# A change to a kernel

A Trainium2 kernel in raw Bass. Each change is traced through the code before it is run; then its result is given, and at the end why.

## The inputs

From the reference program:

~~~python
D_MODEL = 1024
BATCH = 1
SEQ = 1024
DEPTH = 1
N_MIXERS = 2
N_HYENA_LAYERS = (DEPTH + N_MIXERS - 1) // N_MIXERS
N_NA_LAYERS = DEPTH // N_MIXERS
GRID_W = 64
RMS_EPS = 1e-6
HY_SHORT_CONV = 3
HY_EMB_DIM = 33
HY_N_BANDS = (HY_EMB_DIM - 1) // 2
HY_FILTER_WIDTH = 64
HY_FAST_DECAY_PCT = 0.3
HY_SLOW_DECAY_PCT = 1.5
HY_DECAY_TARGET = 1e-2
NA_HEADS = 16
NA_HEAD_DIM = D_MODEL // NA_HEADS
NA_KH = 8
NA_KW = 16
FFN_HIDDEN = -(-8 * D_MODEL // (3 * 256)) * 256
CTX_LEN = 256
GLA_HEADS = 4
GLA_DK = 128
GLA_DV = 256
GLA_KW = GLA_HEADS * GLA_DK
GLA_VW = GLA_HEADS * GLA_DV
GATE_RANK = 16
GATE_NORM = 16.0
CHUNK = 64
ROPE_BASE = 10000.0
POOL_WINDOWS = (2, 4, 8, 16)
POOL_GROUPS = 4
POOL_W = D_MODEL
POOL_GW = POOL_W // POOL_GROUPS
EPS = 1e-6
IN_SPLITS = (GLA_KW, GLA_KW, GLA_VW, GLA_VW, GATE_RANK, GATE_RANK, POOL_W, POOL_W, D_MODEL, D_MODEL)
D_IN = 2 * GLA_KW + 2 * GLA_VW + 2 * GATE_RANK + 2 * POOL_W + 2 * D_MODEL
_drawn_inputs = setup_inputs
def setup_inputs(seed=0):
    out = dict(first_inputs(seed))
    for name, value in second_inputs(seed + 1).items():
        if name != "x":
            out[name + "_2"] = value
    return out
def setup_inputs(seed=0):
    import zlib
    import numpy as np
    out = dict(_drawn_inputs(seed))
    spreads = {}
    factors = {'norm_mix': 2.866,
     'norm_ffn': 10.955,
     'norm_final': 7.892,
     'hy_b_in': 3.208,
     'hy_conv_b': 3.071,
     'hy_f_b1': 8.0,
     'hy_f_b2': 8.0,
     'hy_f_b3': 8.0,
     'hy_f_freq': 8.0,
     'hy_decay': 3.054,
     'b_mod_2': 4.713,
     'hy_b_out': 8.0,
     'ctx_2': 3.375,
     'gla_norm_g_2': 5.334,
     'pool_scale_2': 5.01}
    for name, (base, spread) in spreads.items():
        noise = np.random.default_rng([zlib.crc32(name.encode()), seed]).standard_normal(out[name].shape)
        drawn = base * np.exp(spread * noise) if base else spread * noise
        out[name] = __import__('jax').numpy.asarray(drawn.astype(out[name].dtype))
    for name, factor in factors.items():
        out[name] = (out[name] * factor).astype(out[name].dtype)
    return out
~~~

## The kernel

This version passes the check below. Parts that the changes do not touch are left out, as marked.

~~~python
from contextlib import ExitStack
import numpy as np
import concourse.bass as bass
from concourse import mybir
F32 = mybir.dt.float32
F32R = mybir.dt.float32r
ACT = mybir.ActivationFunctionType
ALU = mybir.AluOpType
ds = bass.ds
P = 128
D = 1024
T = 1024
KT = D // P
# ... lines 14 to 24 left out
HALF = N1 // 2
# ... lines 26 to 41 left out
NVEC = _c
# ... lines 43 to 58 left out
SFWD = [("panel", 0), ("norm",), ("turn", 0), ("turn", 1)]
for _i in range(PAIRS):
    SFWD += [("dft", _i, 0), ("dft", _i, 1)]
    if _i < PAIRS - 2:
        SFWD += [("panel", _i + 1), ("turn", _i + 2)]
SFWD.append(("panel", PAIRS - 1))
X0_SFWD = 8
def sfwd_aux(*job):
    return len([j for j in SFWD[:SFWD.index(job)] if j[0] != "panel"]) + 1
ZPANELS = range(4, 16)
def tap_values_of(n):
    return range(2 * (n - 5), 2 * (n - 4)) if 5 <= n < 13 else ()
def tap_spreads_of(n):
    return range(2 * (n - 6), 2 * (n - 5)) if 6 <= n < 14 else ()
ZTAP = []
for _n in ZPANELS:
# ... lines 75 to 82 stand in the diff
UPS[-1] = [("up2", 1), ("up2b", FPARTS[-1] // 2 - 1)]
for _p, _ups in enumerate(UPS):
    for _u, (_name, _trips) in enumerate(_ups):
        PHASES += [(_name, 4 * _trips, 4 * _trips)]
        if len(_ups) > 1:
            PHASES += [(("normc", "normcb")[_u], 1, 0)]
    PHASES += [(f"down{_p}", 8, 8)]
# ... lines 90 to 95 left out
PHASES += [("normf", 1, 0), ("lr", 1, 0), ("norm3", 1, 0), ("lrx", 1, 1), ("heads", HJ * HEADS, HP * HEADS), ("mixa", 8, 8),
# ... lines 97 to 99 left out
for _name, _jobs, _pan in PHASES:
# ... lines 101 to 109 left out
AUX = {"norm1": 1, "mlp0": 1, "mlp1": 1, "mlp2": 1, "ztap": 2 * N2, "sfwd": len(SFWD) - X0_SFWD, "inv": len(INV), "norm2": 1,
       "normf": 1, "normc": 1, "lr": 1, "heads": HA * HEADS, "pool": 8, "norm4": 1}
for _name, _, _ in PHASES:
# ... lines 113 to 120 left out
    def wait(self, but=0):
# ... lines 122 to 130 left out
def program(nc, d, out):
    ctx = ExitStack()
    with ctx:
# ... lines 134 to 144 left out
        RH = o_wl + 8192
        RA = RH + 65536
        RX = RA + 65536
# ... lines 148 to 150 left out
        vec = at("vec", [P, NVEC], o_vec)
# ... lines 152 to 156 left out
        nv, nr, nq = (at(f"n{x}", [P, 16], o_small + 352 + 64 * k) for k, x in enumerate("vrq"))
# ... lines 158 to 160 left out
        wraw = at("wraw", [P, 2, 8, P], o_raw)
        whi = at("whi", [P, 2, 8, P], o_wh, F32R)
        wlo = at("wlo", [P, 2, 8, P], o_wl, F32R)
        H = at("H", [P, 2, KT, T], RH, F32R)
        A = at("A", [P, 2, KT, T], RA, F32R)
        X = at("X", [P, KT, T], RX)
        TT = [at(f"T{i}", [P, T], RT + 4 * K * i) for i in range(4)]
# ... lines 168 to 238 left out
        ps = [ctx.enter_context(nc.psum_tensor(f"ps{s}", [P, 2 * 512], F32)) for s in range(4)]
# ... lines 240 to 248 left out
        const_in, vec_in, feat_in, filt_in = (sem(f"{x}_in") for x in ("const", "vec", "feat", "filt"))
        x_in = [sem(f"x_in{k}") for k in range(4)]
        raw_in = [sem("raw_in0"), sem("raw_in1")]
        hi_made, split_made = sem("hi_made"), sem("split_made")
        panel_done, aux_done = sem("panel_done"), sem("aux_done")
# ... lines 254 to 256 left out
        def slot(phase, u):
            return (J0[phase] + u) % 4
        def turn(phase, u, i=0, per=0):
# ... lines 260 to 288 left out
        n1, n2 = NormSems("mix", tiles=False), NormSems("ffn", tiles=False)
# ... lines 290 to 319 left out
        x_spilled, rot_in, cx_in = sem("x_spilled"), sem("rot_in"), sem("cx_in")
# ... lines 321 to 340 left out
        def vcol(name, j=0):
            return vec[:, ds(VEC[name] + j, 1)]
# ... lines 343 to 470 left out
        def heads_act(act, h, ch):
# ... lines 472 to 492 left out
            act.wait_ge(panel_done, h * HP + (N0["heads"] + 1))
# ... lines 494 to 506 left out
            act.wait_ge(split_made, h * HP + V_PANEL)
            act.wait_ge(raw_in[V_PANEL % 2], h * (HP // 2 * 16) + (V_PANEL // 2 + 1) * 16)
            steady(act)
            A_(whi[:, V_PANEL % 2, :, :], wraw[:, V_PANEL % 2, :, :], ACT.Copy).then_inc(hi_made, 1)
            act.wait_ge(panel_done, h * HP + (N0["heads"] + 2))
            copied(5, KC[:, :], p(5)[:, 0:TC])
            act.wait_ge(dif_made, h * 4 + 1)
            A_(TT[1][:, :], TT[0][:, :], ACT.Exp, scale=inv).then_inc(exp_made, 1)
            A_(TT[2][:, :], TT[0][:, :], ACT.Exp, scale=-inv).then_inc(exp_made, 1)
            act.wait_ge(exp_made, h * 5 + 2)
            act.wait_ge(dif_made, h * 4 + 2)
            A_(TT[0][:, :], TT[3][:, :], ACT.Exp, scale=inv).then_inc(exp_made, 1)
            act.wait_ge(exp_made, h * 5 + 3)
            A_(TT[3][:, :], TT[3][:, :], ACT.Exp, scale=-inv).then_inc(exp_made, 1)
            act.wait_ge(dif_made, h * 4 + 3)
            A_(KDC[:, :, :], KDC[:, :, :], ACT.Exp, scale=-inv).then_inc(exp_made, 1)
            swap(1, KTt)
            act.wait_ge(dif_made, h * 4 + 4)
            for dr in range(2):
                mid, end = ((CH // 2 - 1, CH - 1), (CH // 2, 0))[dr]
                A_(col[dr][:, 10:18], BB[dr][:, mid::CH], ACT.Exp, scale=inv).then_inc(colexp, 1)
                A_(col[dr][:, 20:28], BB[dr][:, end::CH], ACT.Exp, scale=inv).then_inc(colexp, 1)
                A_(col[dr][:, 28:30], BBC[:, dr, end::CH], ACT.Exp, scale=inv).then_inc(colexp, 1)
                A_(col[dr][:, 30:40], dcol[dr][:, :], ACT.Exp, scale=inv).then_inc(colexp, 1)
# ... lines 531 to 535 left out
            act.wait_ge(panel_done, h * HP + (N0["heads"] + 4))
# ... lines 537 to 543 left out
            for u, dr, chunks in STATE_JOBS:
                act.wait_ge(aux_done, aux_at(h, u - 4))
                for c in chunks:
                    i_ = A_(SR[dr][:, c + (1, -1)[dr], :], p(u)[:, (c % 4) * DV:(c % 4 + 1) * DV], ACT.Copy,
                            scale=col[dr][:, 30 + c:31 + c])
                i_.then_inc(evac[slot("heads", u)], 1)
            for e in range(2):
                act.wait_ge(panel_done, h * HP + (N0["heads"] + 5 + e))
# ... lines 552 to 558 left out
            def gate_a(e):
                u = 25 + 2 * e
                act.wait_ge(panel_done, h * HP + (N0["heads"] + 7 + e))
# ... lines 562 to 568 left out
            A_(nr[:, 0:8], nr[:, 0:8], ACT.Exp, scale=-0.5).then_inc(o_r0, 1)
# ... lines 570 to 572 left out
        def heads_dve(dve, h, ch):
# ... lines 574 to 584 left out
            V_.tensor_scalar(TT[1][:, :], p(0)[:, :], vcol("b_gf", h), 0.0, ALU.add, ALU.min).then_inc(ev(0), 1)
# ... lines 586 to 591 left out
            V_.tensor_scalar(TT[3][:, :], p(1)[:, :], vcol("b_gb", h), 0.0, ALU.add, ALU.min).then_inc(ev(1), 1)
# ... lines 593 to 704 left out
            v, r, q = nv[:, 0:8], nr[:, 0:8], nq[:, 0:8]
# ... lines 706 to 712 left out
            for e in range(2):
                dve.wait_ge(ev(23 + e), evac_at(h, 23 + e))
                i_ = V_.scalar_tensor_tensor(out=OE[e][:, :], in0=OE[e][:, :],
                                             scalar=vec[:, VEC["gla_g"] + e:VEC["gla_g"] + e + 1],
# ... lines 717 to 725 left out
        @block.sync
        def _(sp):
            for t, n in ((feat, "feat"), (fw1, "fw1")):
                sp.dma_start(t[:, :], d[n]).then_inc(feat_in, 16)
# ... lines 730 to 739 stand in the diff
            for t, n in ((fw2, "fw2"), (fw3, "fw3")):
                sp.dma_start(t[:, :], d[n]).then_inc(filt_in, 16)
            def panels(lo, hi):
                assert lo >= 2 and (hi - lo) % 2 == 0
                with sp.Fori(0, (hi - lo) // 2) as i:
                    for u in range(2):
                        n = lo + u + i * 2
                        sp.wait_ge(split_made, n - 1)
# ... lines 748 to 755 left out
            sp.wait_ge(n1.lo, KT)
            sp.wait_ge(n1.acc, KT + 2)
# ... lines 758 to 768 left out
            sp.wait_ge(split_made, 5)
# ... lines 770 to 793 left out
            for n in ZPANELS:
                sp.wait_ge(split_made, n + 2)
                panel(n + 3, (n + 3) % 2)
                for m in tap_spreads_of(n):
                    o = ztap_job("spread", m)
                    sp.wait_ge(evac[slot("ztap", o)], turn("ztap", o) + 1)
# ... lines 800 to 805 left out
            sp.wait_ge(split_made, N0["sfwd"] + 2)
            panel(N0["sfwd"] + 3, (N0["sfwd"] + 3) % 2)
            for m in range(N2):
                o = sfwd_job("dft", m // 2, m % 2)
                sp.wait_ge(evac[slot("sfwd", o)], turn("sfwd", o) + 1)
                sp.dma_start(s1[:, m:m + 1, :], sa[m % 4][:, :].unsqueeze(1)).then_inc(sa_out(m)[0], 16)
                if m % 2 and m < 8:
                    n = N0["sfwd"] + 4 + m // 2
                    sp.wait_ge(split_made, n - 1)
                    panel(n, n % 2)
                if m == 11:
                    for u in range(2):
                        sp.wait_ge(g1_out[u], 16 * (N2 // 2))
                    sp.wait_ge(aux_done, A0["sfwd"] + sfwd_aux("norm"))
# ... lines 820 to 822 left out
                    sp.wait_ge(split_made, N0["wout"])
# ... lines 824 to 829 left out
            sp.wait_ge(aux_done, A0["sfwd"] + sfwd_aux("dft", PAIRS - 1, 1))
# ... lines 831 to 833 left out
            sp.wait_ge(panel_done, N0["wout"])
# ... lines 835 to 848 left out
            sp.dma_start(X[:, :, :], xv).then_inc(xr_in, 16)
            panels(N0["wout"] + 2, N0["second"] + 1)
            sp.wait_ge(panel_done, N0["wout"] + 8)
# ... lines 852 to 861 left out
            def mixed_panels(lo, hi):
                for n in range(lo, hi):
                    for f in loads.get(n, ()):
                        modp(f)
                    sp.wait_ge(split_made, n - 1)
# ... lines 867 to 870 left out
            sp.wait_ge(panel_done, N0["down0"] + 8)
            conditions()
            modp(12)
            modp(13)
# ... lines 875 to 880 stand in the diff
            sp.dma_start(wup_h[:, :], d["wup"][:, 0:DK]).then_inc(wup_in, 16)
            n = N0["lrx"]
            for q in range(2):
                sp.wait_ge(split_made, n + q - 1)
                panel(n + q, (n + q) % 2)
            sp.wait_ge(panel_done, n)
# ... lines 887 to 896 left out
            for u in range(HP):
                sp.wait_ge(split_made, n + u - 1)
                panel(n + u, (n + u) % 2)
                if u == 2:
                    sp.wait_ge(nf1.h, KT)
                    sp.dma_start(xsv, X[:, :, :]).then_inc(x_spilled, 16)
# ... lines 903 to 905 left out
            with sp.Fori(1, HEADS - 1) as h:
                for u in range(HP):
                    sp.wait_ge(split_made, h * HP + (n + u - 1))
# ... lines 909 to 913 left out
            sp.wait_ge(split_made, n - 1)
            panel(n, n % 2)
            sp.wait_ge(aux_done, aux_at(HEADS, 0))
            sp.wait_ge(on_out[0], 16 * 4)
            sp.wait_ge(on_out[1], 16 * 4)
            for q in range(4):
                sp.dma_start(TT[q][:, :], ond[O_ORDER[q], :, :]).then_inc(on_in[q], 16)
# ... lines 921 to 932 stand in the diff
                    pool.wait_ge(panel_done, i * 2 + s - 1)
                    steady(pool)
                    if not (quick and s == 0):
                        nc.gpsimd.tensor_copy(whi[:, s, :, :], wraw[:, s, :, :]).then_inc(hi_made, 1)
                    pool.wait_ge(hi_made, i * 2 + s + 1)
                    nc.gpsimd.tensor_tensor(wlo[:, s, :, :], wraw[:, s, :, :], whi[:, s, :, :].bitcast(F32),
                                            ALU.subtract).then_inc(split_made, 1)
# ... lines 940 to 954 left out
            if NSPLIT % 2:
                n = NSPLIT - 1
                pool.wait_ge(raw_in[0], (n // 2 + 1) * 16)
                pool.wait_ge(panel_done, n - 1)
                nc.gpsimd.tensor_copy(whi[:, 0, :, :], wraw[:, 0, :, :]).then_inc(hi_made, 1)
                pool.wait_ge(hi_made, n + 1)
                nc.gpsimd.tensor_tensor(wlo[:, 0, :, :], wraw[:, 0, :, :], whi[:, 0, :, :].bitcast(F32), ALU.subtract
                                        ).then_inc(split_made, 1)
        @block.tensor
        def _(pe):
            mm = nc.tensor.matmul
            def free(phase, u, i=0, per=0):
                q = turn(phase, u, i, per)
                if not (isinstance(q, int) and q == 0):
                    pe.wait_ge(evac[slot(phase, u)], q)
            def panel_mm(p, ws, act, width, nk, ready=None, order=range(KT), part=range(KT)):
                last = None
                step = min(512, width)
                for q, k in enumerate(order[:nk]):
                    if q not in part:
                        continue
                    if ready is not None:
                        pe.wait_ge(ready[0], ready[1] + q + 1)
                    for w, a in ((whi, 0), (whi, 1), (wlo, 0)):
                        for c in range(width // step):
                            last = mm(p[:, c * step:(c + 1) * step], w[:, ws, k, :],
                                      operand(act, a, k, c * step, step),
start=(q == 0 and w is whi and a == 0), stop=(q == nk - 1 and w is wlo))
                return last
            def panel_jobs(phase, trips, act, nk=8, ready=None, per=4, order=range(KT)):
                n0 = N0[phase]
                with pe.Fori(0, trips) as i:
                    for u in range(per):
                        pe.wait_ge(split_made, i * per + (n0 + u + 1))
                        free(phase, u, i, per)
                        panel_mm(ps[slot(phase, u)], (n0 + u) % 2, act, T, nk, ready, order).then_inc(panel_done, 1)
            def norm_sums(phase, *accs, width=T):
                free(phase, 0)
                j = 0
                for acc, n, full in accs:
                    pe.wait_ge(n.acc, full)
                    for c in range(width // P):
                        last = mm(ps[slot(phase, 0)][:, j:j + 1], acc[:, c * P:(c + 1) * P], ones[:, 0:1],
# ... lines 998 to 1000 left out
            def norm_spread(phase, n, r, width=T):
                pe.wait_ge(n.r, 1)
                for c in range(width // P):
                    last = mm(ps[slot(phase, 0)][:, c * P:(c + 1) * P], r[:, c:c + 1].to_broadcast([P, P]), ident,
                              start=True, stop=True)
                last.then_inc(n.rb, 1)
            def mlp(phase, u, w, src, ready):
                free(phase, u)
                pe.wait_ge(*ready)
                for c in range(2):
                    last = mm(ps[slot(phase, u)][:, c * 512:(c + 1) * 512], w[:, :], src[:, c * 512:(c + 1) * 512],
# ... lines 1012 to 1032 stand in the diff
                for c in range(2):
                    for r in range(2):
                        w = slice(HALF * r, HALF * r + HALF)
                        last = mm(ps[slot("ztap", o)][HALF * c:HALF * c + HALF, r * 512:(r + 1) * 512], hb[w, m, :],
                                  wtap[w, c * 512:(c + 1) * 512], start=True, stop=True)
                last.then_inc(aux_done, 1)
            def tap_spread(m):
                o, v = ztap_job("spread", m), ztap_job("value", m)
                free("ztap", o)
                pe.wait_ge(evac[slot("ztap", v)], turn("ztap", v) + 1)
                for r in range(2):
                    for c in range(2):
                        w = slice(HALF * c, HALF * c + HALF)
                        last = mm(ps[slot("ztap", o)][:, c * 512:(c + 1) * 512],
# ... lines 1047 to 1050 left out
            for o, (kind, j) in enumerate(ZTAP):
                if kind == "panel":
                    pe.wait_ge(split_made, j + 1)
                    free("ztap", o)
                    panel_mm(ps[slot("ztap", o)], j % 2, H, T, 8).then_inc(panel_done, 1)
# ... lines 1056 to 1059 left out
            def turned(i):
                o = sfwd_job("turn", i)
                free("sfwd", o)
                pe.wait_ge(sn_made, i + 1)
                for e in range(KT):
                    last = nc.tensor.transpose(ps[slot("sfwd", o)][:, e * P:(e + 1) * P],
                                               sn[i % 2][:, e, :, :].rearrange("p u a -> p (u a)"), ident)
                last.then_inc(aux_done, 1)
            def forward(i):
                o = sfwd_job("turn", i)
                pe.wait_ge(evac[slot("sfwd", o)], turn("sfwd", o) + 1)
# ... lines 1071 to 1093 left out
            for kind, *j in SFWD:
                if kind == "panel":
                    n = N0["sfwd"] + j[0]
                    o = sfwd_job("panel", j[0])
                    pe.wait_ge(split_made, n + 1)
                    free("sfwd", o)
                    panel_mm(ps[slot("sfwd", o)], n % 2, H, T, 8).then_inc(panel_done, 1)
# ... lines 1101 to 1106 left out
            def sfwd_free(s):
                for u in range(len(SFWD) - 4, len(SFWD)):
                    if slot("sfwd", u) == s:
                        pe.wait_ge(evac[s], turn("sfwd", u) + 1)
# ... lines 1111 to 1195 left out
            pe.wait_ge(split_made, N0["lrx"] + 1)
# ... lines 1197 to 1199 left out
            panel_mm(ps[slot("lr", 0)], ws, HC, TC, 8).then_inc(aux_done, 1)
# ... lines 1201 to 1204 left out
            panel_mm(ps[slot("lrx", 0)], ws, H, T, 8, (n3.lo, 0)).then_inc(panel_done, 1)
# ... lines 1206 to 1210 left out
            for g in range(4):
                for u in range(4):
                    n = N0["pool"] + 4 * g + u
                    pe.wait_ge(split_made, n + 1)
                    free("pool", 6 * g + u)
                    panel_mm(ps[slot("pool", 6 * g + u)], n % 2, H, T, 8).then_inc(panel_done, 1)
                pe.wait_ge(pool_in, 32 * (g + 1))
                for m in range(2):
                    free("pool", 6 * g + 4 + m)
# ... lines 1220 to 1226 left out
            panel_jobs("gb", 2, H)
            panel_jobs("mixb", 2, A, ready=(pb_lo, 0))
            panel_jobs("wout2", 2, H, ready=(m_lo, 0))
            norm_sums("norm4", (TT[2], n4, KT + 2))
            norm_spread("norm4", n4, nr)
        @block.scalar
        def _(act):
# ... lines 1234 to 1238 left out
            def rsqrt(n, w=8, v=nv, r=nr):
                act.wait_ge(n.var, 1)
                ch.link(A_(r[:, 0:w], v[:, 0:w], ACT.Ln))
                A_(r[:, 0:w], r[:, 0:w], ACT.Exp, scale=-0.5).then_inc(n.r0, 1)
            def norm_hi(n, hi, shift, ring=TT):
                for k in range(KT):
                    act.wait_ge(n.h, k + 1)
                    A_(hi(k), ring[k % 2][:, :], ACT.Identity, bias=shift(k)).then_inc(n.hi, 1)
            def h_hi(k):
                return H[:, 0, k, :]
# ... lines 1249 to 1257 stand in the diff
                act.wait_ge(arg_made, l + 1)
                if l:
                    act.wait_ge(aux_done, A0["mlp1"] + 1)
                A_(fh[:, :], fu[:, :], ACT.Sin).then_inc(sin_made, 1)
            def middle(done, count, n, t, f):
                act.wait_ge(done, count)
                steady(act)
                A_(t[:, :], zp[:, 1:T + 1], ACT.Identity, scale=vcol("cw1", f), bias=vcol("cb", f)).then_inc(c_made, 1)
            def first_z(phase, n, f):
                middle(evac[slot(phase, 0)], turn(phase, 0) + 1, n, (ca, cb_)[n % 2], f)
            sine(0)
            act.wait_ge(n1.rb, 1)
            A_(R1[:, :], ps[slot("norm1", 0)][:, :], ACT.Copy).then_inc(evac[slot("norm1", 0)], 1)
# ... lines 1271 to 1282 stand in the diff
                    act.wait_ge(tabs_made, m - 3)
                for r in range(2):
                    i_ = A_(tap[m % 4][:, r * 512:(r + 1) * 512], dec[:, r * 512:(r + 1) * 512], ACT.Exp,
                            scale=tcol[:, r, 0, m:m + 1], bias=tcol[:, r, 1, m:m + 1])
                i_.then_inc(decay_made, 1)
            def tap_abs(m):
                o = ztap_job("value", m)
                act.wait_ge(evac[slot("ztap", o)], turn("ztap", o) + 1)
# ... lines 1291 to 1293 left out
            for n in ZPANELS:
                o = ztap_job("panel", n)
                middle(evac[slot("ztap", o)], turn("ztap", o) + 1, n, (ca, cb_)[n % 2], n // 2 + 8 + 8 * (n % 2))
                if n == ZPANELS[0]:
# ... lines 1298 to 1301 left out
                for m in tap_spreads_of(n):
                    if m % 2:
                        o = ztap_job("spread", m)
                        act.wait_ge(aux_done, A0["ztap"] + ztap_aux("spread", m))
                        if m >= 2:
                            act.wait_ge(g1_out[1], 16 * (m // 2))
                        A_(gsp[1][:, :], ps[slot("ztap", o)][:, :], ACT.Copy).then_inc(evac[slot("ztap", o)], 1)
                for m in tap_values_of(n + 1) if n > ZPANELS[0] else ():
                    decays(m)
            Sv = S[:, :, :].rearrange("p k (a b) -> p k a b", b=N2)
            def gather(i):
                A_(sn[i % 2][:, :, :, :].rearrange("p k u a -> p k a u"), Sv[:, :, :, 2 * i:2 * i + 2], ACT.Copy
# ... lines 1314 to 1317 left out
            act.wait_ge(aux_done, A0["ztap"] + 2 * N2)
# ... lines 1319 to 1321 left out
            for kind, *j in SFWD:
                if kind == "panel":
                    due = j[0]
                elif kind == "turn":
                    i, o = j[0], sfwd_job("turn", j[0])
                    act.wait_ge(aux_done, A0["sfwd"] + sfwd_aux("turn", i))
                    A_(st_[i % 2][:, :], ps[slot("sfwd", o)][:, :], ACT.Copy).then_inc(evac[slot("sfwd", o)], 1)
# ... lines 1329 to 1334 left out
            def filter_out(g):
# ... lines 1336 to 1338 left out
                A_(gq[g % 2][:, :], ps[G_SLOT][:, :], ACT.Copy).then_inc(spec_g, 1)
            def result_out(g):
# ... lines 1341 to 1343 left out
                A_(yi[g % 3][:, :], ps[Y_SLOT][:, :], ACT.Copy).then_inc(spec_ev, 1)
# ... lines 1345 to 1354 left out
            def y_hi_of(e):
                act.wait_ge(y_made, e + 1)
                A_(A[:, 0, e, :], TT[2 + e % 2][:, :], ACT.Copy).then_inc(y_hi, 1)
            def skip_of(e):
# ... lines 1359 to 1361 left out
                A_(TT[e % 2][:, :], S[:, e, :], ACT.Copy, scale=vcol("skip", e)).then_inc(skip_made, 1)
# ... lines 1363 to 1369 left out
            for o, (kind, *j) in enumerate(INV):
                if kind == "rows":
                    c0, w, m0 = j
                    act.wait_ge(aux_done, A0["inv"] + o + 1)
                    A_(YB[:, m0 // 2:m0 // 2 + T // w, c0:c0 + w], ps[slot("inv", o)][:, :].rearrange("p (a b) -> p a b", b=w),
                       ACT.Copy).then_inc(evac[slot("inv", o)], 1)
# ... lines 1376 to 1380 left out
            def residual_squares(ph, n, src, gain=None):
                with act.Fori(0, 2) as i:
                    for u in range(4):
# ... lines 1384 to 1387 left out
                        if gain is not None:
                            gained_hi(n, x, H[:, 0, ds(e, 1), :].rearrange("p a t -> p (a t)"), vcol(gain, e))
# ... lines 1390 to 1392 left out
            residual_squares("wout", n2, X, "norm_ffn")
            rsqrt(n2)
            act.wait_ge(n2.rb, 1)
            A_(TT[3][:, :], ps[slot("norm2", 0)][:, :], ACT.Copy).then_inc(evac[slot("norm2", 0)], 1)
            def ff_act(f, t, g, gturn):
# ... lines 1398 to 1402 left out
                A_(A[:, 0, ds(t, 1), :].rearrange("p a t -> p (a t)"), TT[2][:, :], ACT.Copy).then_inc(ff_hi, 1)
            ff_act(0, 0, slot("first", 0), turn("first", 0))
            ff_act(1, 1, slot("second", 1), turn("second", 1))
            f0 = 0
# ... lines 1407 to 1413 stand in the diff
                    act.wait_ge(crep_in, 16 * p + 32)
                    A_(crep[:, :], crep[:, :], ACT.Silu).then_inc(silu_c, 1)
                for q, (ph, trips) in enumerate(UPS[p]):
                    t0 = 2 * q if p else 2
# ... lines 1418 to 1427 left out
            with act.Fori(0, 2) as i:
                for u in range(4):
# ... lines 1430 to 1433 left out
                    x = X[:, ds(e, 1), :].rearrange("p a t -> p (a t)")
# ... lines 1435 to 1437 left out
                    A_(TT[1][:, :], x, ACT.Square, scale=vcol("norm_final", e)).then_inc(n3.sq, 1)
            rsqrt(n3, 16)
            act.wait_ge(nf1.rb, 1)
            A_(TT[3][:, :], ps[slot("normf", 0)][:, :], ACT.Copy).then_inc(evac[slot("normf", 0)], 1)
            norm_hi(n3, h_hi, lambda k: mod[:, k, 0:1])
            act.wait_ge(aux_done, A0["lr"] + 1)
            A_(LRT[0:48, T:T + TC], ps[slot("lr", 0)][0:48, 0:TC], ACT.Copy).then_inc(evac[slot("lr", 0)], 1)
            act.wait_ge(panel_done, N0["lrx"] + 1)
            A_(LRT[0:48, 0:T], ps[slot("lrx", 0)][0:48, :], ACT.Copy).then_inc(evac[slot("lrx", 0)], 1)
# ... lines 1447 to 1453 left out
            for q, t in enumerate(O_ORDER):
# ... lines 1455 to 1463 left out
                A_(A[:, 0, t, :], src[:, :], ACT.Copy).then_inc(za_hi, 1)
# ... lines 1465 to 1474 left out
            with act.Fori(0, 2) as i:
                for u in range(4):
                    e = i * 4 + u
                    act.wait_ge(ma_made, e + 1)
                    act.dma_start(mad[ds(e, 1), :, :].rearrange("k p t -> (k p) t"),
                                  X[:, ds(e, 1), :].rearrange("p a t -> p (a t)")).then_inc(ma_out, 16)
            act.wait_ge(pool_pad, 1)
            for g in range(4):
# ... lines 1483 to 1486 left out
                for u in range(2):
                    s = slot("pool", 6 * g + u)
                    act.wait_ge(panel_done, N0["pool"] + 4 * g + u + 1)
                    A_(up[u][:, PAD:PAD + T], ps[s][:, :], ACT.Copy).then_inc(evac[s], 1)
                for m in range(2):
                    s = slot("pool", 6 * g + 2 + m)
                    act.wait_ge(panel_done, N0["pool"] + 4 * g + 2 + m + 1)
                    A_(TT[m][:, :], ps[s][:, :], ACT.Silu).then_inc(evac[s], 1)
                for m in range(2):
                    act.wait_ge(evac[slot("pool", 6 * g + 4 + m)], turn("pool", 6 * g + 4 + m) + 1)
                    A_(A[:, 0, 2 * g + m, :], TT[2 + m][:, :], ACT.Copy).then_inc(pb_hi, 1)
            with act.Fori(0, 2) as i:
                for u in range(4):
                    e = i * 4 + u
                    act.wait_ge(panel_done, e + (N0["gb"] + 1))
# ... lines 1502 to 1506 left out
            def merged_hi(e, u):
                act.wait_ge(mb_made, e + 1)
                steady(act)
                A_(H[:, 0, ds(e, 1), :].rearrange("p a t -> p (a t)"), TT[u][:, :], ACT.Copy).then_inc(m_hi, 1)
# ... lines 1511 to 1529 left out
        def _(dve):
# ... lines 1531 to 1535 left out
            def add_square(n, k, acc, tile, tiles=2):
                dve.wait_ge(n.sq, k + 1)
                V_.tensor_tensor(acc, acc, tile, ALU.add).then_inc(n.acc, 1)
                dve.wait_ge(n.acc, k + (tiles + 1))
# ... lines 1540 to 1545 left out
            def norm_rstd(n, phase, v, r, q):
                w = v.shape[1]
                dve.wait_ge(aux_done, A0[phase] + 1)
                V_.tensor_scalar(v, ps[slot(phase, 0)][:, 0:w], 1.0 / D, EPS, ALU.mult, ALU.add).then_inc(n.var, 1)
                newton(n, v, r, q)
            def norm_tiles(n, phase, src, gain, hi=None, lo=None, shift=None, ring=TT, width=T):
                r = ps[slot(phase, 0)][:, 0:width]
                def low(k):
                    dve.wait_ge(n.hi, k + 1)
                    V_.scalar_tensor_tensor(out=lo(k), in0=ring[k % 2][:, :], scalar=shift(k), in1=hi(k).bitcast(F32),
                                            op0=ALU.add, op1=ALU.subtract).then_inc(n.lo, 1)
# ... lines 1557 to 1565 left out
                dve.sem_inc(evac[slot(phase, 0)], 1)
                if hi is not None:
                    low(KT - 1)
            def h_hi(k):
                return H[:, 0, k, :]
            def h_lo(k):
# ... lines 1572 to 1578 stand in the diff
                if l:
                    dve.wait_ge(sin_made, l)
                V_.tensor_scalar(fa[:, :], ps[s][:, :], vcol(f"f_b{l + 1}"), vcol("f_freq"), ALU.add, ALU.mult
                                 ).then_inc(evac[s], 1)
# ... lines 1583 to 1588 stand in the diff
                V_.tensor_scalar(fu[:, :], fa[:, :], PI_LOW, -PI_LOW, ALU.min, ALU.max).then_inc(arg_made, 1)
            def gained_lo(n, e, src, lo, hi, gain):
                dve.wait_ge(n.hi, e + 1)
                V_.scalar_tensor_tensor(out=lo, in0=src, scalar=gain, in1=hi.bitcast(F32), op0=ALU.mult, op1=ALU.subtract
# ... lines 1593 to 1601 stand in the diff
            ch.link(V_.tensor_tensor(t24, v24("cw0"), v24("cw1"), ALU.add))
            ch.link(V_.tensor_tensor(t24, t24, v24("cw2"), ALU.add))
# ... lines 1604 to 1610 stand in the diff
            def z_tile(p, done, count, n, f):
                dve.wait_ge(panel_done, n + 1)
                V_.tensor_scalar(zp[:, 0:T + 2:T + 1], ones[:, 0:2], vcol("b_in", f), None, ALU.mult)
                V_.tensor_tensor(zp[:, 1:T + 1], p[:, :], R1[:, :], ALU.mult).then_inc(done, 1)
                dve.wait_ge(done, count)
            def conv(n, f, t, dst):
                dve.wait_ge(c_made, n + 1)
                ch.link(V_.scalar_tensor_tensor(out=t, in0=zp[:, 0:T], scalar=vcol("cw0", f), in1=t,
                                                op0=ALU.mult, op1=ALU.add))
                ch.link(V_.scalar_tensor_tensor(out=dst, in0=zp[:, 2:T + 2], scalar=vcol("cw2", f), in1=t,
# ... lines 1621 to 1625 left out
                    V_.tensor_tensor(S[:, ds(e, 1), :].rearrange("p a t -> p (a t)"), ca[:, :], cb_[:, :],
                                     ALU.mult).then_inc(s_made, 1)
                    dve.wait_ge(s_made, e + 1)
            for n in range(4):
# ... lines 1630 to 1638 stand in the diff
                dve.wait_ge(aux_done, A0["ztap"] + ztap_aux("value", m))
                dve.wait_ge(decay_made, m + 1)
                V_.tensor_tensor(tap[m % 4][:, :], ps[slot("ztap", o)][:, :], tap[m % 4][:, :], ALU.mult
                                 ).then_inc(evac[slot("ztap", o)], 1)
# ... lines 1643 to 1646 left out
            for n in ZPANELS:
                o = ztap_job("panel", n)
                z_tile(ps[slot("ztap", o)], evac[slot("ztap", o)], turn("ztap", o) + 1, n, n // 2 + 8 + 8 * (n % 2))
# ... lines 1650 to 1654 left out
                for m in tap_spreads_of(n):
                    if m % 2 == 0:
                        o = ztap_job("spread", m)
                        dve.wait_ge(aux_done, A0["ztap"] + ztap_aux("spread", m))
                        if m:
                            dve.wait_ge(g1_out[0], 16 * (m // 2))
                        V_.tensor_copy(gsp[0][:, :], ps[slot("ztap", o)][:, :]).then_inc(evac[slot("ztap", o)], 1)
            def x0_conv(f):
                conv(f + 16, f, ca[:, :], G0[:, f, :])
            def signal_rows(i):
                for u in range(2):
                    m, o = 2 * i + u, sfwd_job("dft", i, u)
                    dve.wait_ge(aux_done, A0["sfwd"] + sfwd_aux("dft", i, u))
# ... lines 1668 to 1671 left out
                    V_.tensor_copy(sa[m % 4][:, :], ps[slot("sfwd", o)][:, :]).then_inc(evac[slot("sfwd", o)], 1)
            for kind, *j in SFWD:
# ... lines 1674 to 1677 left out
                    z_tile(ps[slot("sfwd", o)], evac[slot("sfwd", o)], turn("sfwd", o) + 1, N0["sfwd"] + j[0], j[0])
                elif kind == "norm":
                    o = sfwd_job("norm")
                    dve.wait_ge(aux_done, A0["sfwd"] + sfwd_aux("norm"))
                    V_.reciprocal(rn[:, :].rearrange("p (c e) -> p c e", c=2),
                                  ps[slot("sfwd", o)][:, :].rearrange("p (c t) -> p c t", c=2)[:, :, 0:KT // 2]).then_inc(evac[slot("sfwd", o)], 1)
# ... lines 1684 to 1721 left out
            with dve.Fori(0, 2) as i:
                for u in range(4):
                    e = i * 4 + u
                    dve.wait_ge(panel_done, e + (N0["wout"] + 1))
# ... lines 1726 to 1734 left out
            def ff_dve(f, t, pg, pu, gs, gturn, us, uturn):
                dve.wait_ge(panel_done, pg)
                V_.tensor_tensor(TT[0][:, :], ps[gs][:, :], TT[3][:, :], ALU.mult).then_inc(evac[gs], 1)
                dve.wait_ge(panel_done, pu)
# ... lines 1739 to 1743 left out
                V_.tensor_tensor(A[:, 1, ds(t, 1), :].rearrange("p a t -> p (a t)"), TT[2][:, :],
                                 A[:, 0, ds(t, 1), :].rearrange("p a t -> p (a t)").bitcast(F32),
                                 ALU.subtract).then_inc(ff_lo, 1)
# ... lines 1747 to 1766 left out
            for p, nf in enumerate(FPARTS):
# ... lines 1768 to 1809 left out
                with dve.Fori(0, 2) as i:
                    for u in range(4):
                        e = i * 4 + u
                        dve.wait_ge(panel_done, e + (N0[ph] + 1))
# ... lines 1814 to 1838 left out
            for q, t in enumerate(O_ORDER):
# ... lines 1840 to 1843 left out
                V_.tensor_tensor(A[:, 1, t, :], src[:, :], A[:, 0, t, :].bitcast(F32), ALU.subtract).then_inc(za_lo, 1)
            dve.wait_ge(ga_in, 64)
            with dve.Fori(0, 2) as i:
                for u in range(4):
                    e, s = i * 4 + u, slot("mixa", u)
                    x = X[:, ds(e, 1), :].rearrange("p a t -> p (a t)")
                    dve.wait_ge(panel_done, e + (N0["mixa"] + 1))
# ... lines 1851 to 1859 left out
            for g, w in enumerate(POOL_WINDOWS):
                dve.wait_ge(pool_in, 32 * (g + 1))
                for u in range(2):
# ... lines 1863 to 1872 left out
                    V_.tensor_tensor(pd[u][:, :], pd[u][:, :], up[u][:, PAD:PAD + T], ALU.subtract).then_inc(pd_made, 1)
# ... lines 1874 to 1911 left out
def _constants():
# ... lines 1913 to 1921 left out
    n1, k1 = np.arange(N1, dtype=f8)[:, None], np.arange(HALF, dtype=f8)[None, :]
# ... lines 1923 to 1970 left out
def _layout(x):
    g = {k: np.asarray(v) for k, v in x.items()}
    cols = lambda a: np.asarray(a).reshape(-1, P).T
    vec = np.zeros((P, NVEC), np.float32)
# ... lines 1975 to 2059 left out
~~~

## The check

Each version is built for the chip and then run in the instruction-level simulator with its race detector on. The run must end, and the outputs must be finite and agree with the reference within bounds. A version can fail by a data race, a semaphore race, a deadlock, NaN or inf, wrong values, a read of memory that it has not written, or a refusal by the build. The simulator fills memory that was never written with NaN and refuses most reads of bytes that still belong to an earlier tile.

## Change 1, to the kernel above

~~~diff
--- before.py
+++ after.py
@@ -75,8 +75,8 @@
     ZTAP += [("panel", _n)] + [("value", _m) for _m in tap_values_of(_n)] + [("spread", _m) for _m in tap_spreads_of(_n)]
 def ztap_aux(*job):
     return len([j for j in ZTAP[:ZTAP.index(job)] if j[0] != "panel"]) + 1
-PHASES = [("mlp0", 1, 0), ("zin0", 1, 1), ("norm1", 1, 0), ("zin1", 1, 1), ("mlp1", 1, 0), ("zin2", 1, 1),
-          ("mlp2", 1, 0), ("zin3", 1, 1), ("ztap", len(ZTAP), len(ZPANELS)), ("sfwd", len(SFWD), X0_SFWD),
+PHASES = [("mlp0", 1, 0), ("zin0", 1, 1), ("zin1", 1, 1), ("norm1", 1, 0), ("zin2", 1, 1), ("mlp1", 1, 0),
+          ("zin3", 1, 1), ("mlp2", 1, 0), ("ztap", len(ZTAP), len(ZPANELS)), ("sfwd", len(SFWD), X0_SFWD),
           ("spec", 0, 0), ("inv", len(INV), 0), ("wout", 8, 8), ("first", 1, 1), ("norm2", 1, 0), ("second", 3, 3)]
 UPS = [[(f"up{_p}", _n // 2)] for _p, _n in enumerate(FPARTS)]
 UPS[0] = [("up0", FPARTS[0] // 2 - 1)]
@@ -730,10 +730,12 @@
             def panel(n, s):
                 sp.dma_start(wraw[:, s, :, :], d["panels"][ds(n, 1), :, :].rearrange("a p (k m) -> (a p) k m", k=8)
                              ).then_inc(raw_in[s], 16)
+            xv = d["xT"].rearrange("(k p) t -> p k t", p=P)
+            sp.dma_start(vec[:, :], d["vec"]).then_inc(vec_in, 16)
             panel(0, 0)
-            sp.dma_start(vec[:, :], d["vec"]).then_inc(vec_in, 16)
-            xv = d["xT"].rearrange("(k p) t -> p k t", p=P)
-            for k in range(4):
+            for k in range(2):
+                sp.dma_start(X[:, k, :], xv[:, k, :]).then_inc((cx_in, x_in[0])[k], 16)
+            for k in range(1, 4):
                 sp.dma_start(X[:, 2 * k:2 * k + 2, :], xv[:, 2 * k:2 * k + 2, :]).then_inc(x_in[k], 16)
             panel(1, 1)
             sp.dma_start(cst[:, :], d["cst"]).then_inc(const_in, 16)
@@ -875,6 +877,7 @@
             mixed_panels(N0["up1"] + 2, N0["down1"] + 2)
             panels(N0["down1"] + 2, N0["up2"] + 2)
             sp.wait_ge(panel_done, N0["up2"])
+            sp.wait_ge(cx_in, 16)
             sp.dma_start(CX[:, :, :], d["ctxT"].rearrange("(k p) t -> p k t", p=P)).then_inc(cx_in, 16)
             panels(N0["up2"] + 2, N0["lrx"])
             sp.wait_ge(aux_done, A0["ztap"] + 2 * N2)
@@ -921,12 +924,12 @@
             panels(n + 1, NSPLIT)
         @block.gpsimd
         def _(pool):
-            for s in range(2):
-                pool.wait_ge(raw_in[s], 16)
-                nc.gpsimd.tensor_copy(whi[:, s, :, :], wraw[:, s, :, :]).then_inc(hi_made, 1)
-                pool.wait_ge(hi_made, s + 1)
-                nc.gpsimd.tensor_tensor(wlo[:, s, :, :], wraw[:, s, :, :], whi[:, s, :, :].bitcast(F32), ALU.subtract
-                                        ).then_inc(split_made, 1)
+            pool.wait_ge(raw_in[0], 16)
+            nc.gpsimd.tensor_copy(whi[:, 0, :, :], wraw[:, 0, :, :]).then_inc(hi_made, 1)
+            pool.wait_ge(hi_made, 1)
+            nc.gpsimd.tensor_tensor(wlo[:, 0, :, :], wraw[:, 0, :, :], whi[:, 0, :, :].bitcast(F32), ALU.subtract
+                                    ).then_inc(split_made, 1)
+            pool.wait_ge(split_made, 2)
             def pair(i, quick=False):
                 for s in range(2):
                     pool.wait_ge(raw_in[s], i * 16 + 16)
@@ -1012,21 +1015,26 @@
                               start=True, stop=True)
                 last.then_inc(aux_done, 1)
             mlp("mlp0", 0, fw1, feat, (feat_in, 32))
-            def project(phase, u, ready=None):
+            def project(phase, u, ready=None, part=range(KT)):
                 n = N0[phase] + u
-                pe.wait_ge(split_made, n + 1)
-                free(phase, u)
-                panel_mm(ps[slot(phase, u)], n % 2, H, T, 8, ready).then_inc(panel_done, 1)
+                if part[0] == 0:
+                    pe.wait_ge(split_made, n + 1)
+                    free(phase, u)
+                last = panel_mm(ps[slot(phase, u)], n % 2, H, T, 8, ready, part=part)
+                if part[-1] == KT - 1:
+                    last.then_inc(panel_done, 1)
             project("zin0", 0, (n1.lo, 0))
             pe.wait_ge(const_in, 16)
+            project("zin1", 0, part=range(KT - 2))
             norm_sums("norm1", (TT[2], n1, KT + 2))
-            project("zin1", 0)
+            project("zin1", 0, part=range(KT - 2, KT))
+            project("zin2", 0, part=range(KT // 2))
             norm_spread("norm1", n1, nr)
+            project("zin2", 0, part=range(KT // 2, KT))
             pe.wait_ge(filt_in, 208)
             mlp("mlp1", 0, fw2, fh, (sin_made, 1))
-            project("zin2", 0)
+            project("zin3", 0)
             mlp("mlp2", 0, fw3, fh, (sin_made, 2))
-            project("zin3", 0)
             def tap_values(m):
                 o = ztap_job("value", m)
                 free("ztap", o)
@@ -1249,9 +1257,14 @@
             def gained_hi(n, src, dst, gain):
                 A_(dst, src, ACT.Copy, scale=gain).then_inc(n.hi, 1)
             act.wait_ge(vec_in, 16)
+            A_(nr[:, 0:1], vcol("norm_mix"), ACT.Copy, scale=vcol("norm_mix"))
             for k in range(KT):
-                act.wait_ge(x_in[k // 2], 16)
+                act.wait_ge(x_in[k // 2] if k else cx_in, 16)
                 gained_hi(n1, X[:, k, :], H[:, 0, k, :], vcol("norm_mix", k))
+            act.wait_ge(raw_in[1], 16)
+            act.wait_ge(hi_made, 1)
+            A_(whi[:, 1, :, :], wraw[:, 1, :, :], ACT.Copy).then_inc(hi_made, 1)
+            for k in range(KT):
                 square(n1, X[:, k, :], k)
             rsqrt(n1)
             def sine(l):
@@ -1271,12 +1284,12 @@
             act.wait_ge(filt_in, 208)
             ch.link(A_(dec[:, :], dec[:, :], ACT.Abs))
             first_z("zin0", 0, 8)
+            first_z("zin1", 1, 16)
             sine(1)
-            first_z("zin1", 1, 16)
+            first_z("zin2", 2, 9)
+            first_z("zin3", 3, 17)
             act.wait_ge(arg_made, 3)
             A_(hb[:, :, :].rearrange("p a b -> p (a b)"), fu[:, :], ACT.Sin).then_inc(hb_made, 1)
-            first_z("zin2", 2, 9)
-            first_z("zin3", 3, 17)
             def decays(m):
                 if m >= 4:
                     act.wait_ge(aux_done, A0["ztap"] + ztap_aux("spread", m - 4))
@@ -1407,7 +1420,7 @@
             for p, nf in enumerate(FPARTS):
                 last = p == len(FPARTS) - 1
                 if last:
-                    act.wait_ge(cx_in, 16)
+                    act.wait_ge(cx_in, 32)
                     for k in range(KT):
                         square(ncx, CX[:, k, :], k, SS)
                 else:
@@ -1572,7 +1585,7 @@
                 return H[:, 1, k, :]
             def x_tile(k):
                 return X[:, k, :]
-            def argument(l):
+            def argument_turns(l):
                 phase, u = f"mlp{l}", 0
                 s = slot(phase, u)
                 dve.wait_ge(aux_done, A0[phase] + 1)
@@ -1583,6 +1596,7 @@
                 dve.wait_ge(evac[s], turn(phase, u) + 1)
                 ch.link(V_.tensor_scalar(fu[:, :], fa[:, :], 1.0 / (2 * np.pi), MAGIC, ALU.mult, ALU.add))
                 ch.link(V_.tensor_scalar(fu[:, :], fu[:, :], MAGIC, None, ALU.subtract))
+            def argument_rest(l):
                 for cst_ in (C1, C2, C3):
                     ch.link(V_.scalar_tensor_tensor(out=fa[:, :], in0=fu[:, :], scalar=-cst_, in1=fa[:, :],
                                                     op0=ALU.mult, op1=ALU.add))
@@ -1593,9 +1607,6 @@
                                         ).then_inc(n.lo, 1)
             sum_start(n1, TT[2][:, :])
             dve.wait_ge(vec_in, 16)
-            for k in range(KT):
-                gained_lo(n1, k, X[:, k, :], H[:, 1, k, :], H[:, 0, k, :], vcol("norm_mix", k))
-                add_square(n1, k, TT[2][:, :], TT[k % 2][:, :])
             def v24(name):
                 return vec[:, VEC[name]:VEC[name] + 24]
             t24 = TT[3][:, 0:24]
@@ -1604,7 +1615,16 @@
             ch.link(V_.tensor_tensor(t24, t24, v24("b_in"), ALU.mult))
             ch.link(V_.tensor_tensor(v24("cb"), v24("cb"), t24, ALU.add))
             ch.link(V_.tensor_scalar(v24("b_in"), v24("b_in"), -1.0, None, ALU.mult))
-            argument(0)
+            argument_turns(0)
+            for k in range(KT):
+                gained_lo(n1, k, X[:, k, :], H[:, 1, k, :], H[:, 0, k, :], vcol("norm_mix", k))
+            dve.wait_ge(hi_made, 2)
+            dve.wait_ge(split_made, 1)
+            V_.tensor_tensor(wlo[:, 1, :, :], wraw[:, 1, :, :], whi[:, 1, :, :].bitcast(F32), ALU.subtract
+                             ).then_inc(split_made, 1)
+            for k in range(KT):
+                add_square(n1, k, TT[2][:, :], TT[k % 2][:, :])
+            argument_rest(0)
             norm_rstd(n1, "norm1", nv[:, 0:8], nr[:, 0:8], nq[:, 0:8])
             dve.wait_ge(const_in, 16)
             dve.wait_ge(evac[slot("norm1", 0)], turn("norm1", 0) + 1)
@@ -1630,9 +1650,10 @@
                 ph = f"zin{n}"
                 s = slot(ph, 0)
                 z_tile(ps[s], evac[s], turn(ph, 0) + 1, n, n // 2 + 8 + 8 * (n % 2))
+                if n % 2:
+                    argument_turns(n // 2 + 1)
+                    argument_rest(n // 2 + 1)
                 s_conv(n, n // 2, n % 2)
-                if n < 2:
-                    argument(n + 1)
             ch.link(V_.memset(gacc[:, :], 0.0))
             def tap_made(m):
                 o = ztap_job("value", m)
~~~

### Trace

1. The diff, hunk by hunk.
 - PHASES: zin1 before norm1, zin2 before mlp1, zin3 before mlp2. This moves J0 slots and A0/N0 offsets.
 - sync: vec load before panel 0. X tile 0 goes on `cx_in`, tile 1 on `x_in[0]`, the rest in pairs on `x_in[1..3]`.
 - sync, later: a wait `cx_in` 16 before the CX load.
 - gpsimd: only panel 0 is split there, then a wait `split_made` 2.
 - PE: `project` gains `part`, and its calls are reordered.
 - ACT: a one-column activation into nr; the hi loop separated from the squares; panel 1's whi copied by ACT.
 - ACT: `first_z` and `sine` reordered; `cx_in` 32 for the context squares.
 - DVE: `argument` split in two, the n1 loops separated, panel 1's wlo subtracted on DVE, zin loop reordered.

2. Slots. Old order: mlp0 0, zin0 1, norm1 2, zin1 3, mlp1 0, zin2 1, mlp2 2, zin3 3. New order: mlp0 0, zin0 1, zin1 2, norm1 3, zin2 0, mlp1 1, zin3 2, mlp2 3. Eight jobs in either order, so ztap starts at the same slot. N0 of zin0..3 stays 0..3; A0 of mlp0, norm1, mlp1, mlp2 keeps its relative order. Both tables are symbolic. This closes.

3. PE order: mlp0 (slot 0), zin0 (1), zin1 k 0..5 (2), norm sums (3), zin1 k 6..7, zin2 k 0..3 (0), norm spread (3), zin2 rest, mlp1 (1), zin3 (2), mlp2 (3). zin2 in slot 0 needs mlp0's evacuation, which `argument_turns(0)` gives early on DVE. mlp1 in slot 1 needs zin0's z_tile; zin3 in slot 2 needs zin1's; mlp2 in slot 3 needs norm1's evacuation. Does norm1 get enough increments for that turn? ACT's R1 copy gives one `evac`, as before.

4. PSUM accumulation across split groups. zin1 is open in slot 2 (two banks) while norm_sums uses slot 3, and zin2 is open in slot 0 while norm_spread uses slot 3. Each slot is `[P, 2*512]` fp32, 4 KiB, two banks, so no `first_mm` falls in another group's bank; the Trainium skill's PSUM page says it clears only the bank it targets. In panel_mm, `start=(q == 0 ...)` and `stop=(q == nk - 1 ...)` use q from the full enumeration, so each partial call keeps the flags right. `last` is non-None in every part. `panel_done` comes once, on the final part. This closes.

5. `split_made`. Panel 0: gpsimd 1. Panel 1: DVE, after `split_made` 1 and `hi_made` 2, gives 2. gpsimd then waits for 2 before `pair`. `hi_made`: gpsimd 1; ACT waits for `hi_made` 1 and then gives 2. Every order is chained, and the pool's next increments come after 2. Is DVE's wait on ACT circular?
 - ACT: hi loop needs vec, `cx_in`, `x_in`; then `raw_in[1]` 16, `hi_made` 1; then squares.
 - DVE: turns(0) needs mlp0; gained_lo needs n1.hi; then `hi_made` 2, `split_made` 1; then add_square.
 No cycle. Can `raw_in[1]` exceed 16 by then? Panel 3 is issued only after `split_made` 2, so the wait is sound.

6. Squares ring. `square` on ACT presumably writes TT[k%2] and waits on n.acc for reuse; DVE's add_square for k gives n.acc. With the loops apart, ACT does all squares while DVE does all adds. The handshake is sq to acc only. `sum_start` fills TT[2], giving the first acc counts; its order is unchanged. DVE's t24 uses TT[3], not the ring. This closes so far as printed.

7. n1.hi and n1.lo counts: ACT gives hi k+1 after each tile, DVE waits for k+1. PE's zin0 waits `n1.lo` q+1. The lo of all tiles comes before acc. zin1 and zin2 have no `ready`, but PE has already waited for lo 8 in zin0. SP's `n1.lo` KT and `n1.acc` KT+2 waits stay. X is read by the squares until acc 10, so that later overwrite remains covered.

8. `cx_in`. Tile 0's DMA gives 16; ACT waits for 16 at k=0. SP waits for 16 before issuing CX, which gives 32; ACT's later wait is 32. Does another reader still use 16? DVE's reads of CX are partly left out; normal tiles ride on ncx sems after ACT's squares. The only printed consumers are the two ACT lines. Old `x_in[0]` covered two tiles at 16; now tile 1 alone. k=1 waits `x_in[0]`, k=2,3 `x_in[1]`: right. DVE reads X[:, k] only after n.hi, which ACT gives after its DMA wait. Later x_in users, if any, are not printed; x_in[0] still totals 16.

9. The added activation: `A_(nr[:, 0:1], vcol("norm_mix"), ACT.Copy, scale=vcol("norm_mix"))`. It reads vec after `vec_in`. nr is later written by rsqrt's `ch.link(A_(r[:, 0:w], v, ACT.Ln))` on the same engine, with no semaphore between the two writes directly. Could that be a write-after-write race? Between them stand sixteen activations, and rsqrt waits `n.var`, which follows from DVE's reads of norm1, from PE, from n.acc, from the squares, all later ACT instructions on a strict FIFO. A detector that takes a later completion on the in-order engine as covering earlier ones sees it ordered. Legality: [P,1] fp32 in, out and pointer scale, all SBUF. vec's b_in and cb columns are rewritten by DVE, not norm_mix.

10. DVE rewrites TT[3], vec columns before turns(0); fa and fu then stay untouched across gained_lo, wlo and add_square until `argument_rest(0)`. Rest reads fu after `ch.link` in turns, so the chain is synchronised. `argument_turns(l)` for l>0 waits `sin_made` l before writing fa, and fu too. l=1 is called at n=1, after z_tile(1); ACT's sine(0) runs right after rsqrt. Sine(0) needs only `arg_made` 1, from rest(0), which precedes norm_rstd. Fine.

11. DVE/ACT/PE loop. DVE n=0: z_tile(0) needs R1; s_conv(0) needs c_made 1 from first_z zin0. n=1: z_tile(1) writes zp. Is c_made's reader done? ACT's first_z zin1 waits on evac of zin1, then reads zp. After z_tile(1), DVE runs turns(1), which waits mlp1's aux.
 - PE reaches mlp1 after zin2, in slot 1 (zin0 evacuated), with `sin_made` 1. Satisfied.
 - `argument_rest(1)` gives `arg_made` 2; s_conv(1) needs c_made 2, from ACT first_z zin1, which now precedes sine(1). Good.
 - ACT sine(1): `arg_made` 2 and aux mlp1; it writes fh after mlp1 read it. Good.
 - n=2: z_tile(2) needs zin2; it overwrites zp after s_conv(1) waited c_made 2. ACT first_z zin2 follows.
 - PE zin3 needs slot 2: z_tile(1). mlp2 needs `sin_made` 2.
 - n=3: z_tile(3), turns(2): mlp2 aux, `sin_made` 2; rest gives `arg_made` 3; ACT first_z zin3 needs only z_tile(3), then hb's Sin at 3. s_conv(3) needs c_made 4. No cycle.

12. mlp1's wait `filt_in` 208 now falls after zin2's panel. Panel 2's raw load needs SP `split_made` 1 or so in the unchanged `panels` style, and zin2 needs split 3 from the pool's pair, whose waits are `panel_done` 1 for panel 2. In `pair`, panel n overwrites whi slot n%2 after `panel_done` n-1: zin1's part reads slot 1 until `panel_done` 2, and panel 3 waits for 2. Panel 2 needs ACT/DVE nothing. SP's wait order among filt loads and panels is left out; none printed depends on mlp1.

13. `steady(pool)` and `quick` are unchanged; `pair` uses absolute counts i*2+s+1, matched by i=1 start at 3. `whi[:, 1]` written by ACT: PE reads after `split_made` 2, which follows `hi_made` 2 through DVE. The pool's rewrite for panel 3 follows its own wait on 2. wraw slot 1 reload follows `split_made` 2, so both ACT's and DVE's reads are done. Operand dtypes F32R output of ACT Copy and DVE subtract both occur already in `heads_act` and gained_lo.

14. Forecast: no printed line leaves an access unordered or a wait unmet. The riskiest new access is panel 1's split over ACT and DVE, closed by `dve.wait_ge(hi_made, 2)`, `dve.wait_ge(split_made, 1)` and `pool.wait_ge(split_made, 2)`. Residual risk lies in the left-out lines, such as `square`'s first waits and any unseen `cx_in` reader. A pass is expected.

Verdict before the run: it passes the check (chance of passing: 77 in 100).

### Result

The version passed the check. It also gave the right result on a Trainium2 chip.

## Why change 1 passed

A near version failed with a semaphore race:

~~~text
SemaphoreRace: Pool (I-940) increments semaphore 110:hi_made from 2 to 3 and is not ordered after DVE (I-9663)'s wait for it >= 2, which can be met by Activation (I-8193) (incremented it to 2) and also by this update: on hardware the wait may pass after either.
~~~

From that version to this one:

~~~diff
--- before.py
+++ after.py
@@ -930,4 +930,5 @@
             nc.gpsimd.tensor_tensor(wlo[:, 0, :, :], wraw[:, 0, :, :], whi[:, 0, :, :].bitcast(F32), ALU.subtract
                                     ).then_inc(split_made, 1)
+            pool.wait_ge(split_made, 2)
             def pair(i, quick=False):
                 for s in range(2):
~~~

The easiest place to break is panel 1's split, now made by two engines that share `hi_made` and `split_made` with Pool. Pool raises `hi_made` to 1, Activation waits for that and raises it to 2, and DVE waits with `dve.wait_ge(hi_made, 2)`. Pool's next increment, for panel 2 in `pair`, takes it to 3.

Inside `pair` the waits printed before that copy are `raw_in[0]` at 32 and `pool.wait_ge(panel_done, i * 2 + s - 1)`, which is 1 here; `steady(pool)` stands there too, with its body left out. Neither printed wait follows DVE's wait or Activation's increment to 2: zin0 needs DVE's eight `n1.lo` increments, which come before DVE's wait and need only Activation's `gained_hi` increments, which come before its copy to `whi`, and the panel 2 load, by the rule `sp.wait_ge(split_made, n - 1)` in `panels` (the call itself is left out), waits for `split_made` at 1, which is Pool's own.

The line `pool.wait_ge(split_made, 2)` closes this. Only DVE's subtract raises `split_made` from 1 to 2, and DVE issues it after its wait on `hi_made` has passed. So Pool's increment to 3 is ordered after that wait.

The near version lacks exactly this line. Its message names Pool (I-940) raising `hi_made` from 2 to 3, unordered after DVE (I-9663)'s wait for 2, with Activation (I-8193) as the intended increment. The rule is that a wait must not be meetable by a different increment that is ordered neither after the wait nor after the increments that the wait counted.

The trace in hindsight. The forecast was right. Step 5 decided it: "the pool's next increments come after 2", closed in step 14 by `pool.wait_ge(split_made, 2)`.

Step 1 is false in "A0/N0 offsets" for every offset that the printed hunks use: the panel phases keep their order among themselves and so do the aux phases, so N0 of zin0..3 and A0 of mlp0, norm1, mlp1 and mlp2 do not move. Step 8 is false in "The only printed consumers are the two ACT lines": `sp.wait_ge(cx_in, 16)` is a third printed wait. Step 9 is false in "sixteen activations": 8 `gained_hi`, 1 copy to `whi` and 8 squares make 17. Step 12 is false in "Panel 2 needs ACT/DVE nothing": its split waits for `split_made` at 2, which DVE gives after Activation's copy.

Step 2 assumed a starting slot of 0, step 6 guessed `square`'s body, and step 8 left unseen `cx_in` readers open. The pass shows no failure from these.

To carry over. When one link of a counted split moves from a single engine to others, check that the original engine's next increment of each shared semaphore is ordered after every new wait, or after the increments that the wait counts, for instance by a wait on something the waiting engine does afterwards.
